# Two-layer forward pass: gated mixer, forgetting attention, convolutional feed-forward

A Trainium2 kernel in raw Bass, and a series of changes to it. Each change is traced through the code, then its result is given.

The kernel runs 256 tokens through an even mixer layer, an odd attention layer, a feed-forward block after each, and a final norm. The sync engine streams weight pieces into the four slots of `raw`; the scalar engine writes each piece's float32r high part to `wh` (the vector engine that of the first piece's first half), the vector engine writes the remainder to `wl`, and the tensor engine multiplies both into the PSUM tensors `psT` and `psA`. Activations are turned by transposes into `psT` (into `psA` for `n == 3` of `s` 1 and 3) and split the same way into `H`, with the high part in columns `0:TOK` and the low part in `TOK:`. Every engine has its own program, and counting semaphores such as `s_high`, `s_low`, `s_used`, `s_turn` and `s_turned` order them. The first weight piece and the first chunk of `x` are handled in halves, with their own semaphores, so that the products can start early.

## The inputs

The reference program's inputs, by name, type and shape:

~~~text
x: float32 [1, 256, 2048]
norm_mix_g: float32 [2, 2048]
norm_ffn_g: float32 [2, 2048]
final_norm_g: float32 [2048]
w_in_even: float32 [1, 2048, 3072]
ln_v_g: float32 [1, 4, 256]
ln_v_b: float32 [1, 4, 256]
w_spatial: float32 [1, 4, 128, 128]
b_spatial: float32 [1, 4, 128]
w_pool: float32 [1, 4, 256, 256]
pool_scale: float32 [1, 1024]
w_out_even: float32 [1, 2048, 2048]
w_in_odd: float32 [1, 2048, 6160]
b_forget: float32 [1, 16]
w_out_odd: float32 [1, 2048, 2048]
w_up: float32 [2, 2048, 11264]
conv_w: float32 [2, 3, 11264]
conv_b: float32 [2, 11264]
w_down: float32 [2, 5632, 2048]
~~~

## The kernel

This version passes the check below. Parts that the changes do not touch are left out, as marked.

~~~python
from contextlib import ExitStack
import concourse.bass as bass
from concourse import mybir
ALU = mybir.AluOpType
ACT = mybir.ActivationFunctionType
F32 = mybir.dt.float32
F32R = mybir.dt.float32r
AX_X = mybir.AxisListType.X
P = 128
RING = 4
LEAD = 3
PIECE = 2048
KC = 16
TOK = 256
EPS = 1e-6
MASKED = -3.0e38
def at(const, step=0, r=0):
    return const if isinstance(r, int) and r == 0 else r * step + const
def value(eng, expr):
    return expr if isinstance(expr, int) else eng.snap(expr)
def build(nc, x_in, norm_mix_g, norm_ffn_g, final_norm_g, w_in_even, ln_v_g, ln_v_b, w_spatial,
          b_spatial, w_pool, pool_scale, w_out_even, w_in_odd, b_forget, w_out_odd, w_up, conv_w,
          conv_b, w_down, out, c_dram):
    D = x_in.shape[2]
    FF = w_down.shape[1]
    HEADS = b_forget.shape[1]
    FT = FF // P
    GROUP = 4
    NG = FT // GROUP
    AW = D // 2
    AG = ln_v_g.shape[1]
    GD = AW // AG
    assert (D, FF, GD, HEADS) == (2048, 5632, 256, 16) and x_in.shape[1] == TOK
    N_V0 = 0
    N_POOL = 8
    N_U = [(16, 17), (18, 20), (21, 22), (23, 24)]
    N_WPOOL = 19
    N_GATE = [20, 21, 22, 24]
    N_OUT0 = 25
    N_FFN = [41, 41 + 132 + 64]
    N_MIX1 = N_FFN[0] + 12 * NG
    N_OUT1 = N_MIX1 + 48
    N_END = N_FFN[1] + 12 * NG
# ... lines 44 to 46 left out
    Q_POOL, Q_U, Q_WPOOL = 0, [4, 9, 10, 11], 5
    Q_FFN = [12, 12 + 4 * NG + 16]
    Q_MIX1 = 12 + 4 * NG
    A_OUT0, A_FFN, A_OUT1 = 0, [4, 4 + 4 * NG + 4], 4 + 4 * NG
    def by_rows(w):
        return w.rearrange("(k p) n -> p k n", p=P)
    GAIN = [0, 2 * KC, KC, 3 * KC]
    X_READY = [0, A_OUT0, A_FFN[0] + 4 * (NG - 1), A_OUT1, A_FFN[1] + 4 * (NG - 1)]
    Q_READY = [0, Q_FFN[0], Q_MIX1, Q_FFN[1], Q_FFN[1] + 4 * NG]
    FFN_LINKS, HEAD_LINKS = 4, 8
    W_IN0, W_OUT0, W_IN1, W_OUT1 = (by_rows(w[0]) for w in (w_in_even, w_out_even, w_in_odd, w_out_odd))
    W_UP = [by_rows(w_up[l]) for l in range(2)]
    W_DOWN = [by_rows(w_down[l]) for l in range(2)]
    W_POOL = w_pool[0].rearrange("g (k p) n -> p (g k) n", p=P)
    X_IN = x_in[0].rearrange("(t p) d -> p t d", p=P)
    OUT = out[0].rearrange("(t p) d -> p t d", p=P)
    with ExitStack() as ctx:
        def sb(name, shape, dt=F32):
            return ctx.enter_context(nc.sbuf_tensor(name, shape, dt))
        def sem(name):
            return ctx.enter_context(nc.semaphore(name))
        psT = ctx.enter_context(nc.psum_tensor("ps_turned", [P, 4, 512], F32))
        psA = ctx.enter_context(nc.psum_tensor("ps_straight", [P, 4, 512], F32))
        x = sb("x", [P, 2, D])
        H = sb("h_split", [P, KC, 2 * TOK], F32R)
        Y = sb("y_split", [P, KC, 2 * TOK], F32R)
        raw = sb("w_raw", [P, RING, PIECE])
        wh = sb("w_high", [P, RING, PIECE], F32R)
        wl = sb("w_low", [P, RING, PIECE], F32R)
        wf_split = sb("wf_split", [P, KC, 2 * HEADS], F32R)
        cols = sb("feature_columns", [P, 88])
        taps = sb("conv_columns", [P, 2, 4, 2 * FT])
# ... lines 79 to 81 left out
        diag = sb("diag", [P, 2, P])
        small = sb("small", [P, 160])
        causal = sb("causal", [P, P])
        work = sb("work", [P, 5760])
        ssq = small[:, 0:8].rearrange("p (t n) -> p t n", t=2)
        ms, sd, rr, nt = (small[:, 8 + 2 * i:10 + 2 * i] for i in range(4))
        rstd = small[:, 16:18]
        vsum, vmu, vsq, vvar, vsd, vrr, vnt = (small[:, 24 + 8 * i:32 + 8 * i] for i in range(7))
        rmax, nmax, rsum, rinv = (small[:, 80 + 2 * i:82 + 2 * i] for i in range(4))
        cq = small[:, 88:120].rearrange("p (t h) -> p t h", t=2)
        inv_count = small[:, 120:136]
        both_parts = small[0:2 * HEADS, 136:136 + HEADS]
        spare = work[:, 3584:4096].rearrange("p (m t) -> p m t", m=2)
        z = work[:, 0:2048].rearrange("p (t d) -> p t d", t=2)
        rows = work[0:88, 5184:5312]
        conv_rows = work[0:2 * FT, 2048:3072].rearrange("p (l j c) -> p l j c", l=2, j=4)
        WT = work[:, 2048:2560].rearrange("p (g t) -> p g t", g=AG)
        WTsum = work[:, 2560:3072].rearrange("p (g t) -> p g t", g=AG)
        bs = work[:, 3072:3584].rearrange("p (g t) -> p g t", g=AG)
        pp, pa, pb = (work[:, 4096 + 544 * i:4640 + 544 * i].rearrange("p (m t) -> p m t", m=2) for i in range(3))
        w_sp = work[:, 4640:5152].rearrange("p (g s) -> p g s", g=AG)
# ... lines 103 to 121 left out
        final_g = work[:, 0:2048]
        scaled = raw[:, 0:2, :]
        s_raw = [sem(f"raw_landed{i}") for i in range(RING)]
        s_x = [sem(f"x_landed{i}") for i in range(4)]
        s_gains = sem("mixer_gains_landed")
        s_rows = sem("rows_landed")
        s_conv = sem("conv_rows_landed")
        s_sp = sem("spatial_landed")
        s_bs = sem("spatial_bias_landed")
        s_wf = sem("forget_weights_landed")
        s_fg = sem("final_gain_landed")
        s_high = sem("high_ready")
        s_x_a = sem("first_half_of_x_chunk0_landed")
        s_raw_a = sem("first_half_of_piece0_landed")
        s_high_a = sem("first_half_of_piece0_high")
        s_turn_a = sem("first_half_of_chunk0_turned")
        s_turned_a = sem("first_half_of_chunk0_h_ready")
        s_low = sem("low_ready")
        s_used = sem("piece_used")
        s_const = sem("constants_ready")
        s_vec = sem("vectors_turned")
        s_cols = sem("columns_ready")
        s_spT = sem("spatial_turned")
        s_WT = sem("spatial_weights_ready")
        s_wsum = sem("spatial_sums_done")
        s_wsr = sem("spatial_sums_read")
        s_wp = sem("pool_product_done")
        s_turn = sem("x_turned")
        s_turn_hi = sem("turned_high")
        s_turned = sem("h_ready")
        s_sq = sem("squares_summed")
        s_ms = sem("mean_square_ready")
# ... lines 154 to 215 left out
        s_fin1 = sem("scalar_part_ready")
        s_out = sem("out_stored")
        s_vc = sem("vector_chain")
        s_ac = sem("scalar_chain")
        def quad(w, q, c):
            return w[:, 4 * q:4 * q + 4, 512 * c:512 * c + 512]
        def half(w, k, c):
            return w[:, 8 * k:8 * k + 8, c:c + 256]
        def turned_bank(s, n, kk):
            ps, b = (psA, 0) if n == 3 and s in (1, 3) else (psT, 2 * (n % 2))
            return ps[:, b + kk // 2, TOK * (kk % 2):TOK * (kk % 2) + TOK]
        block = ctx.enter_context(nc.Block())
        @block.sync
        def _(sp):
            def load(c, src, r=0):
                if not (isinstance(r, int) and c < RING):
                    sp.wait_ge(s_low, at(c - RING + 1, 12, r))
                kk = src.shape[1]
                sp.dma_start(raw[:, c % RING, :].rearrange("p (k n) -> p k n", k=kk), src)\
                    .then_inc(s_raw[c % RING], 16)
            for c in range(2):
                for q in range(4):
                    if c == 0 and q == 0:
                        piece0 = raw[:, 0, :].rearrange("p (k n) -> p k n", k=4)
                        src = quad(W_IN0, 0, 2)
                        sp.dma_start(x[:, :, 0:256], X_IN[:, :, 0:256]).then_inc(s_x_a, 16)
                        sp.dma_start(x[:, :, 256:512], X_IN[:, :, 256:512]).then_inc(s_x[0], 16)
                        sp.dma_start(piece0[:, 0:2, :], src[:, 0:2, :]).then_inc(s_raw_a, 16)
                        sp.dma_start(piece0[:, 2:4, :], src[:, 2:4, :]).then_inc(s_raw[0], 16)
                        continue
                    if c == 0:
                        sp.dma_start(x[:, :, 512 * q:512 * q + 512], X_IN[:, :, 512 * q:512 * q + 512])\
                            .then_inc(s_x[q], 16)
                    load(N_V0 + 4 * c + q, quad(W_IN0, q, 2 + c))
                if c == 0:
                    sp.dma_start(rows[32:64, :], norm_ffn_g.rearrange("l (m p) -> (l m) p", p=P)).then_inc(s_rows, 16)
                    sp.dma_start(rows[64:72, :], pool_scale[0].rearrange("(m p) -> m p", p=P)).then_inc(s_rows, 16)
                    sp.dma_start(rows[72:80, :], ln_v_g[0].rearrange("g (m p) -> (g m) p", p=P)).then_inc(s_rows, 16)
                    sp.dma_start(rows[80:88, :], ln_v_b[0].rearrange("g (m p) -> (g m) p", p=P)).then_inc(s_rows, 16)
                    for l in range(2):
                        sp.dma_start(conv_rows[:, l, 0:3, :], conv_w[l].rearrange("j (m p) -> m j p", p=P)).then_inc(s_conv, 16)
                        sp.dma_start(conv_rows[:, l, 3, :], conv_b[l].rearrange("(m p) -> m p", p=P)).then_inc(s_conv, 16)
                    sp.dma_start(w_sp, w_spatial[0].rearrange("g t s -> t g s")).then_inc(s_sp, 16)
                    sp.dma_start(bs, b_spatial[0:1, :, :].to_broadcast([P, AG, P])).then_inc(s_bs, 16)
            for j in range(4):
                for k in range(2):
# ... lines 262 to 269 left out
            def load_ffn(l):
                B = N_FFN[l]
                def panels(c, g, pair, r=0):
                    for j, first in enumerate((0, FF)):
                        for k in range(2):
                            col = value(sp, at(512 * g + 256 * pair + first, 512, r))
                            load(c + 2 * j + k, W_UP[l][:, 8 * k:8 * k + 8, bass.ds(col, 256)], r)
                def down(c, g, r=0):
                    row = value(sp, at(4 * g, 4, r))
                    for n in range(4):
                        load(c + n, W_DOWN[l][:, bass.ds(row, 4), 512 * n:512 * n + 512], r)
# ... lines 281 to 308 left out
            for t in range(2):
                for h in range(2):
                    sp.wait_ge(s_fin0, 2 * t + h + 1)
                    sp.dma_start(OUT[:, t, 640 * h:640 * h + 640], scaled[:, t, 640 * h:640 * h + 640]).then_inc(s_out, 16)
            sp.wait_ge(s_out, 96)
        @block.gpsimd
        def _(pool):
# ... lines 316 to 353 left out
        def _(a):
            def fenced(ins, s, count):
                ins.then_inc(s, 1)
                a.wait_ge(s, count)
            chain = [0]
            def link(ins):
                chain[0] += 1
                fenced(ins, s_ac, chain[0])
            def high(c, r=0):
                s = c % RING
                if isinstance(r, int) and c >= N_END:
                    return
                a.wait_ge(s_raw[s], at(16 * (c // RING + 1), 16 * 12 // RING, r))
                if not (isinstance(r, int) and c < RING):
                    a.wait_ge(s_used, at(c - RING + 1, 12, r))
                a.activation(wh[:, s, :], raw[:, s, :], ACT.Copy).then_inc(s_high, 1)
            def copy_low_half(q, slot, c, r=0, bank=None):
                if c is not None:
                    a.wait_ge(s_used, at(c + 1, 12, r))
                if not (isinstance(r, int) and q == 0):
                    a.wait_ge(s_added, at(q, 4, r))
                src = psT[:, 2 * slot:2 * slot + 2, TOK:] if bank is None else psA[:, bank:bank + 2, TOK:]
                fenced(a.activation(spare, src, ACT.Copy), s_spare, at(q + 1, 4, r))
            def squares(s, n):
                if s == 0:
                    a.wait_ge(s_x[n], 16)
                    if n == 0:
                        a.wait_ge(s_x_a, 16)
                else:
                    a.wait_ge(s_xadd, X_READY[s] + n + 1)
                    if n == 0:
                        a.wait_ge(s_added, Q_READY[s])
                for t in range(2):
                    ins = a.activation(spare.rearrange("p m t -> p (m t)"), x[:, t, 512 * n:512 * n + 512], ACT.Square,
                                       accum_out=ssq[:, t, n:n + 1])
                    if t == 0:
                        link(ins)
                fenced(ins, s_sq, 4 * s + n + 1)
            def turned_high(s, n):
                if s == 0 and n == 0:
                    a.wait_ge(s_turn_a, 1)
                else:
                    a.wait_ge(s_turn, 4 * s + n + 1)
                for kk in range(4):
                    k = 4 * n + kk
                    if s == 0 and n == 0 and kk == 2:
                        a.wait_ge(s_turn, 1)
                    ins = a.activation(H[:, k, 0:TOK], turned_bank(s, n, kk),
                                       ACT.Copy, scale=cols[:, GAIN[s] + k:GAIN[s] + k + 1])
                    if kk % 2:
                        fenced(ins, s_turn_hi, 8 * s + 2 * n + kk // 2 + 1)
            def root(s):
                a.wait_ge(s_ms, s + 1)
                fenced(a.activation(sd, ms, ACT.Sqrt), s_sd, s + 1)
            a.dma_start(rows[0:32, :], norm_mix_g.rearrange("l (m p) -> (l m) p", p=P)).then_inc(s_gains, 16)
            a.wait_ge(s_const, 3)
            link(a.activation(small[:, 136:152], ones[:, 0:16], ACT.Square))
            a.wait_ge(s_cols, 1)
            turned_high(0, 0)
            a.wait_ge(s_raw[0], 16)
            a.activation(wh[:, 0, PIECE // 2:], raw[:, 0, PIECE // 2:], ACT.Copy).then_inc(s_high, 1)
            squares(0, 0)
            for n in range(1, 4):
                turned_high(0, n)
                if n < LEAD:
                    high(n)
            def gelu_v(c):
                a.wait_ge(s_used, N_V0 + 4 * c + 4)
                if c == 0:
                    a.wait_ge(s_diag, 1)
# ... lines 424 to 439 left out
            def pooled_high(j):
                a.wait_ge(s_p, j + 1)
                fenced(a.activation(Y[:, 2 * j:2 * j + 2, 0:TOK], pa[:, :, 16:], ACT.Copy), s_phi, j + 1)
            def yb_high(j):
                a.wait_ge(s_added, Q_WPOOL + j + 1)
                for m in range(2):
                    i = 2 * j + m
                    ins = a.activation(Y[:, 8 + i, 0:TOK], wp_sum[j % 2][:, m, :], ACT.Copy, scale=cols[:, 64 + i:65 + i])
                fenced(ins, s_ybhi, j + 1)
            def gelu_u(j):
                a.wait_ge(s_u, j + 1)
                fenced(a.activation(ub, ub, ACT.Gelu), s_gelu, j + 1)
            def ya_high(j):
                a.wait_ge(s_ya, j + 1)
                if j == 0:
                    a.wait_ge(s_used, N_WPOOL + 1)
                fenced(a.activation(Y[:, 2 * j:2 * j + 2, 0:TOK], ub, ACT.Copy), s_yahi, j + 1)
            for n in range(N_OUT0 + 16):
# ... lines 458 to 506 left out
            def silu(l, pair, g, r=0):
                q = 44 * l + 4 * g + 2 * pair
                a.wait_ge(s_conved, at(q + 1, 4, r))
                fenced(a.activation(cc[0], cc[0], ACT.Silu), s_silu, at(q // 2 + 1, 2, r))
            def act_high(l, pair, g, free, r=0, to=0):
                i = 22 * l + 2 * g + pair
                a.wait_ge(s_act, at(i + 1, 2, r))
                a.wait_ge(s_used, at(free + 1, 12, r))
                y = 4 * to + 2 * pair
                fenced(a.activation(Y[:, y:y + 2, 0:TOK], act, ACT.Copy), s_acthi, at(i + 1, 2, r))
# ... lines 517 to 588 left out
            def head_exp(hh, r=0):
                a.wait_ge(s_mx, at(hh + 1, 4, r))
                a.activation(probs[:, 0:P], probs[:, 0:P], ACT.Exp, bias=nmax[:, 0:1], accum_out=rsum[:, 0:1])
                fenced(a.activation(probs[:, P:3 * P], probs[:, P:3 * P], ACT.Exp, bias=nmax[:, 1:2],
                                    accum_out=rsum[:, 1:2]), s_exp, at(hh + 1, 4, r))
            def head_probsT(hh, bank, r=0):
                a.wait_ge(s_pt, at(hh + 1, 4, r))
                if not (isinstance(r, int) and hh == 0):
                    a.wait_ge(s_att, at(hh, 4, r))
                fenced(a.activation(probsT, bank[:, 0:3 * P], ACT.Copy), s_ptc, at(hh + 1, 4, r))
            def head_high(hh, bank, r=0):
                a.wait_ge(s_att, at(hh + 1, 4, r))
                fenced(a.activation(Y[:, bass.ds(at(hh, 4, r), 1), 0:TOK].rearrange("p a t -> p (a t)"), bank[:, 0:TOK],
                                    ACT.Copy), s_atthi, at(hh + 1, 4, r))
            def heads_of_group(first, r=0):
                c = N_MIX1 + 12 * first
                for k in range(12):
# ... lines 606 to 627 left out
                    if k == 5:
                        a.wait_ge(s_used, at(c + 4, 12, r))
                        if first == 0:
                            a.wait_ge(s_rstd, 3)
# ... lines 632 to 664 left out
            def last_square(t, n):
                i = 4 * t + n
                a.wait_ge(s_xlast, i + 1)
                fenced(a.activation(spare.rearrange("p m t -> p (m t)"), x[:, t, 512 * n:512 * n + 512], ACT.Square,
                                    accum_out=ssq[:, t, n:n + 1]), s_sqlast, i + 1)
            def last_root(t):
                a.wait_ge(s_mslast, t + 1)
                fenced(a.activation(sd[:, t:t + 1], ms[:, t:t + 1], ACT.Sqrt), s_sdlast, t + 1)
            def finish(t):
                a.wait_ge(s_final, t + 1)
                fenced(a.activation(scaled[:, t, 1280:D], scaled[:, t, 1280:D], ACT.Copy, scale=rstd[:, t:t + 1]),
                       s_fin1, t + 1)
                a.dma_start(OUT[:, t, 1280:D], scaled[:, t, 1280:D]).then_inc(s_out, 16)
# ... lines 678 to 687 left out
        def _(ve):
            def fenced(ins, s, count):
                ins.then_inc(s, 1)
                ve.wait_ge(s, count)
            chain = {"n": 0, "r": 0, "step": 0}
            def link(ins):
                chain["n"] += 1
                fenced(ins, s_vc, at(chain["n"], chain["step"], chain["r"]))
            def low(c, r=0):
                if isinstance(r, int) and c >= N_END:
                    return
                s = c % RING
                ve.wait_ge(s_high, at(c + 1, 12, r))
                if not (isinstance(r, int) and c < RING):
                    ve.wait_ge(s_used, at(c - RING + 1, 12, r))
                ve.tensor_tensor(wl[:, s, :], raw[:, s, :], wh[:, s, :].bitcast(F32), ALU.subtract).then_inc(s_low, 1)
            def add_halves(to, q, slot, r=0, bank=None):
                ve.wait_ge(s_spare, at(q + 1, 4, r))
                src = psT[:, 2 * slot:2 * slot + 2, 0:TOK] if bank is None else psA[:, bank:bank + 2, 0:TOK]
                fenced(ve.tensor_tensor(to, src, spare, ALU.add), s_added, at(q + 1, 4, r))
            def per_token(ap, factor):
                return ve.tensor_tensor(ap, ap, factor.unsqueeze(1).to_broadcast([P, 2, TOK]), ALU.mult)
            def split_low(y, src, high_done, count, signal):
                ve.wait_ge(high_done, count)
                fenced(ve.tensor_tensor(Y[:, y:y + 2, TOK:], src, Y[:, y:y + 2, 0:TOK].bitcast(F32), ALU.subtract),
                       signal, count)
            def turned_low(s, n):
                for kk in range(4):
                    k = 4 * n + kk
                    if kk % 2 == 0:
                        ve.wait_ge(s_turn_hi, 8 * s + 2 * n + kk // 2 + 1)
                    ins = ve.scalar_tensor_tensor(
                        out=H[:, k, TOK:], in0=turned_bank(s, n, kk),
                        scalar=cols[:, GAIN[s] + k:GAIN[s] + k + 1], in1=H[:, k, 0:TOK].bitcast(F32),
                        op0=ALU.mult, op1=ALU.subtract)
                    if s == 0 and n == 0 and kk == 1:
                        ins.then_inc(s_turned_a, 1)
                        ve.wait_ge(s_raw_a, 16)
                        fenced(ve.tensor_copy(wh[:, 0, 0:PIECE // 2], raw[:, 0, 0:PIECE // 2]), s_high_a, 1)
                fenced(ins, s_turned, 4 * s + n + 1)
            def add_to_x(i, n, c, r=0):
                ve.wait_ge(s_used, at(c + 1, 12, r))
                for t in range(2):
                    xc = x[:, t, 512 * n:512 * n + 512]
                    ins = ve.tensor_tensor(xc, xc, psA[:, 2 * (i % 2) + t, :], ALU.add)
                fenced(ins, s_xadd, at(i + 1, 4, r))
            def mean_square(s):
                ve.wait_ge(s_sq, 4 * s + 4)
                link(ve.tensor_reduce(ms, ssq, AX_X, ALU.add))
                fenced(ve.tensor_scalar(ms, ms, 1.0 / D, EPS, ALU.mult, ALU.add), s_ms, s + 1)
# ... lines 738 to 747 left out
            def spread_rstd(s):
                ve.wait_ge(s_sd, s + 1)
                refined_rsqrt(rstd, ms, sd, rr, nt)
                for t in range(2):
                    ins = ve.tensor_scalar(diag[:, t, :], ident[:, :], rstd[:, t:t + 1], None, ALU.mult)
                fenced(ins, s_diag, s + 1)
            def take_rstd(s):
                ve.wait_ge(s_bc, s + 1)
                bank = psA[:, 3, :] if s else psT[:, 1, :]
                fenced(ve.tensor_copy(rstdT[:, :], bank[:, 0:TOK]), s_rstd, s + 1)
# ... lines 758 to 773 left out
            def pool_windows(j):
                W = 2 << j
# ... lines 776 to 792 left out
            def yb_low(j):
                ve.wait_ge(s_ybhi, j + 1)
                for m in range(2):
                    i = 2 * j + m
                    ins = ve.scalar_tensor_tensor(out=Y[:, 8 + i, TOK:], in0=wp_sum[j % 2][:, m, :], scalar=cols[:, 64 + i:65 + i],
                                                  in1=Y[:, 8 + i, 0:TOK].bitcast(F32), op0=ALU.mult, op1=ALU.subtract)
                fenced(ins, s_yblo, j + 1)
            def u_ready(j):
                add_halves(ub, Q_U[j], j % 2)
                fenced(per_token(ub, rstdT[:, :]), s_u, j + 1)
# ... lines 803 to 874 left out
            def take_up(l, j, g, r=0):
                q = Q_FFN[l] + 4 * g + j
                add_halves(up[:, :, 2:], q, j % 2, r)
                fenced(per_token(up[:, :, 2:], rstdT[:, :]), s_up, at(44 * l + 4 * g + j + 1, 4, r))
# ... lines 879 to 890 left out
            def product(l, pair, g, r=0):
                i = 22 * l + 2 * g + pair
                ve.wait_ge(s_silu, at(i + 1, 2, r))
                fenced(ve.tensor_tensor(act, cc[0], cc[1], ALU.mult), s_act, at(i + 1, 2, r))
            def act_low(l, pair, g, r=0, to=0):
                i, y = 22 * l + 2 * g + pair, 4 * to + 2 * pair
                ve.wait_ge(s_acthi, at(i + 1, 2, r))
                fenced(ve.tensor_tensor(Y[:, y:y + 2, TOK:], act, Y[:, y:y + 2, 0:TOK].bitcast(F32), ALU.subtract),
                       s_actlo, at(i + 1, 2, r))
# ... lines 900 to 971 left out
            def take_qk(j, first, r=0):
                q = Q_MIX1 + 4 * first + j
                buf = qk[j // 2][j % 2]
                add_halves(buf, q, j % 2, r)
                fenced(per_token(buf, rstdT[:, :] if j % 2 else q_rstdT), s_qk, at(4 * first + j + 1, 4, r))
# ... lines 977 to 990 left out
            def head_probs(hh, r=0):
                ve.wait_ge(s_exp, at(hh + 1, 4, r))
                link(ve.reciprocal(rinv, rsum))
                ve.tensor_scalar(probs[:, 0:P], probs[:, 0:P], rinv[:, 0:1], None, ALU.mult)
                fenced(ve.tensor_scalar(probs[:, P:3 * P], probs[:, P:3 * P], rinv[:, 1:2], None, ALU.mult),
                       s_pr, at(hh + 1, 4, r))
            def head_low(hh, bank, r=0):
                ve.wait_ge(s_atthi, at(hh + 1, 4, r))
                y = bass.ds(at(hh, 4, r), 1)
                fenced(ve.tensor_tensor(Y[:, y, TOK:].rearrange("p a t -> p (a t)"), bank[:, 0:TOK],
                                        Y[:, y, 0:TOK].rearrange("p a t -> p (a t)").bitcast(F32), ALU.subtract),
                       s_attlo, at(hh + 1, 4, r))
# ... lines 1003 to 1073 left out
            def last_mean_square(t):
                ve.wait_ge(s_sqlast, 4 * t + 4)
                link(ve.tensor_reduce(ms[:, t:t + 1], ssq[:, t, :], AX_X, ALU.add))
                fenced(ve.tensor_scalar(ms[:, t:t + 1], ms[:, t:t + 1], 1.0 / D, EPS, ALU.mult, ALU.add), s_mslast, t + 1)
            def finish(t):
                one = slice(t, t + 1)
                ve.wait_ge(s_sdlast, t + 1)
                refined_rsqrt(rstd[:, one], ms[:, one], sd[:, one], rr[:, one], nt[:, one], last=s_final, count=t + 1)
                for h in range(2):
                    part = scaled[:, t, 640 * h:640 * h + 640]
                    ve.tensor_scalar(part, part, rstd[:, one], None, ALU.mult).then_inc(s_fin0, 1)
# ... lines 1085 to 1090 left out
                last_add(1, n)
            last_mean_square(1)
            finish(1)
        @block.tensor
        def _(pe):
            def turned_half(c, k, slot, acts, r=0):
                s = c % RING
                hi = wh[:, s, :].rearrange("p (k n) -> p k n", k=8)
                lo = wl[:, s, :].rearrange("p (k n) -> p k n", k=8)
                pe.wait_ge(s_high, at(c + 1, 12, r))
                for m in range(2):
                    for kk in range(8):
                        K = 8 * k + kk
                        pe.matmul(psT[:, 2 * slot + m, :], hi[:, kk, P * m:P * m + P], acts[:, K, :], start=(K == 0),
                                  stop=False, skip_group_check=True)
                pe.wait_ge(s_low, at(c + 1, 12, r))
                for m in range(2):
                    for kk in range(8):
                        K = 8 * k + kk
                        ins = pe.matmul(psT[:, 2 * slot + m, TOK:], lo[:, kk, P * m:P * m + P], acts[:, K, 0:TOK],
                                        start=False, stop=(K == KC - 1), skip_group_check=True)
                ins.then_inc(s_used, 1)
            def turned_panel(c, slot, acts, r=0):
                for k in range(2):
                    hi = wh[:, (c + k) % RING, :].rearrange("p (k n) -> p k n", k=8)
                    pe.wait_ge(s_high, at(c + k + 1, 12, r))
                    for m in range(2):
                        for kk in range(8):
                            K = 8 * k + kk
                            pe.matmul(psT[:, 2 * slot + m, :], hi[:, kk, P * m:P * m + P], acts[:, K, :],
                                      start=(K == 0), stop=False, skip_group_check=True)
                for k in range(2):
                    lo = wl[:, (c + k) % RING, :].rearrange("p (k n) -> p k n", k=8)
                    pe.wait_ge(s_low, at(c + k + 1, 12, r))
                    for m in range(2):
                        for kk in range(8):
                            K = 8 * k + kk
                            ins = pe.matmul(psT[:, 2 * slot + m, TOK:], lo[:, kk, P * m:P * m + P], acts[:, K, 0:TOK],
                                            start=False, stop=(K == KC - 1), skip_group_check=True)
                    ins.then_inc(s_used, 1)
            def straight_quad(c, slot, acts, k0, first, last, r=0):
                s = c % RING
                hi = wh[:, s, :].rearrange("p (k n) -> p k n", k=4)
                lo = wl[:, s, :].rearrange("p (k n) -> p k n", k=4)
                def product(t, kk, weights, al, begin, end):
                    a0 = P * t + (TOK if al else 0)
                    return pe.matmul(psA[:, 2 * slot + t, :], acts[:, k0 + kk, a0:a0 + P], weights[:, kk, :],
                                     start=begin, stop=end)
                pe.wait_ge(s_high, at(c + 1, 12, r))
                for t in range(2):
                    for kk in range(4):
                        product(t, kk, hi, False, first and kk == 0, False)
                        product(t, kk, hi, True, False, False)
                pe.wait_ge(s_low, at(c + 1, 12, r))
                for t in range(2):
                    for kk in range(4):
                        ins = product(t, kk, lo, False, False, last and kk == 3)
                ins.then_inc(s_used, 1)
            def transpose_x(s, n):
                if n < 2:
                    if s:
                        pe.wait_ge(s_added, Q_READY[s])
                        if s == 3:
                            pe.wait_ge(s_attlo, HEADS)
                else:
                    pe.wait_ge(s_turned, 4 * s + n - 1)
                if s:
                    pe.wait_ge(s_xadd, X_READY[s] + n + 1)
                else:
                    pe.wait_ge(s_x_a if n == 0 else s_x[n], 16)
                for kk in range(4):
                    if s == 0 and n == 0 and kk == 2:
                        ins.then_inc(s_turn_a, 1)
                        pe.wait_ge(s_x[0], 16)
                    for t in range(2):
                        ins = pe.transpose(turned_bank(s, n, kk)[:, P * t:P * t + P],
                                           x[:, t, 512 * n + P * kk:512 * n + P * kk + P], ident[:, :])
                ins.then_inc(s_turn, 1)
            def spread(s):
                pe.wait_ge(s_diag, s + 1)
                bank = psA[:, 3, :] if s else psT[:, 1, :]
                for t in range(2):
                    ins = pe.matmul(bank[:, P * t:P * t + P], ones[:, :], diag[:, t, :], start=(t == 0), stop=True,
                                    skip_group_check=True)
                ins.then_inc(s_bc, 1)
            def warm(count):
                for _ in range(count):
                    pe.matmul(psA[:, 3, 0:P], ident[:, :], ones[:, :], start=True, stop=True)
            def first_quad():
                hi = wh[:, 0, :].rearrange("p (k n) -> p k n", k=4)
                lo = wl[:, 0, :].rearrange("p (k n) -> p k n", k=4)
                for kk in range(4):
                    if kk == 0:
                        pe.wait_ge(s_turned_a, 1)
                        pe.wait_ge(s_high_a, 1)
                    if kk == 2:
                        transpose_x(0, 1)
                        pe.wait_ge(s_turned, 1)
                        pe.wait_ge(s_high, 1)
                    for t in range(2):
                        for al in (0, TOK):
                            pe.matmul(psA[:, t, :], H[:, kk, al + P * t:al + P * t + P], hi[:, kk, :],
                                      start=(kk == 0 and al == 0), stop=False)
                pe.wait_ge(s_low, 1)
                for t in range(2):
                    for kk in range(4):
                        ins = pe.matmul(psA[:, t, :], H[:, kk, P * t:P * t + P], lo[:, kk, :], start=False, stop=False)
                ins.then_inc(s_used, 1)
            pe.wait_ge(s_const, 3)
            warm(6)
            pe.wait_ge(s_gains, 16)
            pe.transpose(psA[:, 2, 0:32], rows[0:32, :], ident[0:32, 0:32]).then_inc(s_vec, 1)
            transpose_x(0, 0)
            warm(5)
            for c in range(2):
                for q in range(4):
                    n = N_V0 + 4 * c + q
                    if n == 0:
                        first_quad()
                    else:
                        if c == 0:
                            pe.wait_ge(s_turned, q + 1)
                        straight_quad(n, c, H, 4 * q, q == 0, q == 3)
                    if n in (0, 1):
                        transpose_x(0, n + 2)
                    if n == 3:
                        pe.wait_ge(s_rows, 16 * 4)
                        pe.transpose(psT[:, 2, 8 * FT:8 * FT + 88], rows, ident[0:88, 0:88])
                        pe.wait_ge(s_conv, 16 * 4)
                        for l in range(2):
                            for j in range(4):
                                ins = pe.transpose(psT[:, 2 + l, 2 * FT * j:2 * FT * j + 2 * FT], conv_rows[:, l, j, :],
                                                   ident[0:2 * FT, 0:2 * FT])
                            ins.then_inc(s_vec, 1)
                        pe.wait_ge(s_sp, 16)
                        for g in range(AG):
                            ins = pe.transpose(psT[:, 0, P * g:P * g + P], w_sp[:, g, :], ident[:, :])
                        ins.then_inc(s_spT, 1)
                    if n == 4:
# ... lines 1230 to 1240 left out
            def pool_product(g):
# ... lines 1242 to 1244 left out
                if g == 0:
                    pe.wait_ge(s_low, N_WPOOL + 1)
                    pe.wait_ge(s_z, 2)
                if g >= 2:
                    pe.wait_ge(s_added, Q_WPOOL + g - 1)
                pe.wait_ge(s_plo, g + 1)
                for m in range(2):
                    bank = psA[:, 2 * (g % 2) + m, :]
                    for kk in range(2):
                        K = 2 * g + kk
                        pe.matmul(bank, hi[:, K, P * m:P * m + P], Y[:, K, :], start=(kk == 0), stop=False,
                                  skip_group_check=True)
                        ins = pe.matmul(bank[:, TOK:], lo[:, K, P * m:P * m + P], Y[:, K, 0:TOK], start=False,
                                        stop=(kk == 1), skip_group_check=True)
                ins.then_inc(s_wp if g < 3 else s_used, 1)
            for j in range(4):
                for k in range(2):
# ... lines 1262 to 1267 left out
                if j == 1:
                    pe.wait_ge(s_zn, 1)
                    pe.wait_ge(s_added, Q_WPOOL + 4)
                    for g in range(AG):
                        for m in range(2):
                            for b in range(2):
                                c0 = TOK * m + P * b
                                ins = pe.matmul(psA[:, g, c0:c0 + P], z[:, b, GD * g + P * m:GD * g + P * m + P],
                                                WT[:, g, :], start=(c0 == 0), stop=True, skip_group_check=True)
                    ins.then_inc(s_gate, 1)
            for n, (c, q) in enumerate(OUT0_ORDER):
# ... lines 1279 to 1282 left out
                if c == 0:
                    pe.wait_ge(s_yblo if q >= 2 else s_yalo, 2 * (q % 2) + 2)
                straight_quad(N_OUT0 + n, c % 2, Y, 4 * q, n % 4 == 0, n % 4 == 3)
                if n in (4, 8, 12):
                    transpose_x(1, n // 4 - 1)
            def panel(l, g, j, c, r=0):
                q = Q_FFN[l] + 4 * g + j
                if g or j >= 2 or not isinstance(r, int):
                    pe.wait_ge(s_added, at(q - 1, 4, r))
                turned_panel(c, j % 2, H, r)
            def down(l, g, c, r=0, frm=0, transposes=False):
                if frm:
                    pe.wait_ge(s_actlo, 22 * l + 2 * g + 2)
                else:
                    pe.wait_ge(s_actlo, at(22 * l + 2 * g + 2, 2, r))
                for n in range(4):
                    i = A_FFN[l] + 4 * g + n
                    pe.wait_ge(s_xadd, at(i - 1, 4, r))
                    straight_quad(c + n, n % 2, Y, 4 * frm, True, True, r)
                    if transposes and n >= 1:
                        transpose_x(2, n - 1)
            def last_down(c):
                pe.wait_ge(s_actlo, 4 * NG)
                pe.wait_ge(s_added, Q_FFN[1] + 4 * NG)
                for t in range(2):
                    for n in range(4):
                        if t == 0 and n % 2 == 0:
                            pe.wait_ge(s_xadd, A_FFN[1] + 4 * (NG - 2) + 3 + n // 2)
                        bank, s = (psT if t else psA)[:, n, :], (c + n) % RING
                        hi = wh[:, s, :].rearrange("p (k n) -> p k n", k=4)
                        lo = wl[:, s, :].rearrange("p (k n) -> p k n", k=4)
                        if t == 0:
                            pe.wait_ge(s_high, c + n + 1)
                        for kk in range(4):
                            a0 = P * t
                            pe.matmul(bank, Y[:, 4 + kk, a0:a0 + P], hi[:, kk, :], start=(kk == 0), stop=False)
                            pe.matmul(bank, Y[:, 4 + kk, TOK + a0:TOK + a0 + P], hi[:, kk, :], start=False, stop=False)
                        if t == 0:
                            pe.wait_ge(s_low, c + n + 1)
                        for kk in range(4):
                            ins = pe.matmul(bank, Y[:, 4 + kk, P * t:P * t + P], lo[:, kk, :], start=False, stop=(kk == 3))
                        ins.then_inc(s_last, 1)
            def ffn(l):
                B, s = N_FFN[l], 1 + 2 * l
                pe.wait_ge(s_turned, 4 * s + 3)
                turned_half(B, 0, 0, H)
                transpose_x(s, 3)
                turned_half(B + 1, 0, 1, H)
                pe.wait_ge(s_turned, 4 * s + 4)
                turned_half(B + 2, 1, 0, H)
                spread(s)
# ... lines 1334 to 1351 left out
            def scores(hh, bank, group, r=0):
# ... lines 1353 to 1361 left out
                pe.matmul(bank[:, P:3 * P], qT[:, m, P:TOK], kT[:, m, :], start=False, stop=True,
                          skip_group_check=True).then_inc(s_sc, 1)
            def turn_probs(hh, bank, r=0):
                pe.wait_ge(s_pr, at(hh + 1, 4, r))
                if not (isinstance(r, int) and hh == 0):
                    pe.wait_ge(s_attlo, at(hh, 4, r))
                for b in range(3):
                    ins = pe.transpose(bank[:, P * b:P * b + P], probs[:, P * b:P * b + P], ident[:, :])
                ins.then_inc(s_pt, 1)
            def attend(hh, bank, group, r=0):
# ... lines 1372 to 1376 left out
                pe.matmul(bank[:, P:TOK], v[:, 1, f:f + P], probsT[:, TOK:3 * P], start=False, stop=True,
                          skip_group_check=True).then_inc(s_att, 1)
            def forget_sums():
                pe.wait_ge(s_wfs, 2)
                pe.wait_ge(s_turned, 12)
                for k in range(KC):
                    ins = pe.matmul(psA[0:2 * HEADS, 2, :], wf_split[:, k, :], H[:, k, :], start=(k == 0),
                                    stop=(k == KC - 1))
                ins.then_inc(s_f, 1)
# ... lines 1386 to 1395 left out
            def cumulate():
# ... lines 1397 to 1404 left out
                pe.matmul(r1, lf[:, 0, :], ones[:, :], start=True, stop=False)
                pe.matmul(r1, lf[:, 1, :], tri, start=False, stop=True).then_inc(s_c, 1)
            SB, AB = psA[:, 2, :], psA[:, 3, :]
            def heads_of_group(first, r=0):
                c, hh = N_MIX1 + 12 * first, 4 * first
                for k in range(12):
                    if k < 4:
                        if first == 0:
                            pe.wait_ge(s_turned, 8 + k + 1)
                            if k == 0:
                                pe.wait_ge(s_xadd, A_FFN[0] + 4 * NG - 1)
# ... lines 1416 to 1418 left out
                    else:
                        j = (k - 4) // 2
                        q = Q_MIX1 + 4 * first + j
                        if k % 2 == 0:
                            if first or j >= 2:
                                pe.wait_ge(s_added, at(q - 1, 4, r))
                            else:
                                pe.wait_ge(s_turned, 12)
                        turned_half(c + k, k % 2, j % 2, H, r)
                    if first == 0 and k == 0:
# ... lines 1429 to 1474 left out
NAMES = ["x", "norm_mix_g", "norm_ffn_g", "final_norm_g", "w_in_even", "ln_v_g", "ln_v_b", "w_spatial", "b_spatial",
         "w_pool", "pool_scale", "w_out_even", "w_in_odd", "b_forget", "w_out_odd", "w_up", "conv_w", "conv_b", "w_down"]
def kernel(**inputs):
# ... lines 1478 to 1482 left out
    for name in NAMES:
        a = np.ascontiguousarray(inputs[name])
        arrays[f"in_{name}"] = a
        args.append(nc.dram_tensor(f"in_{name}", a.shape, mybir.dt.from_np(a.dtype), kind="ExternalInput").ap())
    result = nc.dram_tensor("result", arrays["in_x"].shape, F32, kind="ExternalOutput").ap()
    c_dram = nc.dram_tensor("c_rows", (arrays["in_b_forget"].shape[1], arrays["in_x"].shape[1]), F32,
# ... lines 1489 to 1493 left out
~~~

## The check

Each version is built for the chip and then run in the instruction-level simulator with its race detector on. The run must end, and the outputs must be finite and agree with the reference within bounds. A version can fail by a data race (a PSUM bank conflict among them), a semaphore race, a deadlock, NaN or inf, wrong values, a read of memory that it has not written, or a refusal by the build. The simulator fills memory that was never written with NaN and refuses most reads of bytes that still belong to an earlier tile.

## Change 1, to the kernel above

~~~diff
--- before.py
+++ after.py
@@ -133,9 +133,11 @@
         s_high = sem("high_ready")
         s_x_a = sem("first_half_of_x_chunk0_landed")
         s_raw_a = sem("first_half_of_piece0_landed")
-        s_high_a = sem("first_half_of_piece0_high")
-        s_turn_a = sem("first_half_of_chunk0_turned")
-        s_turned_a = sem("first_half_of_chunk0_h_ready")
+        s_high_a = sem("first_quarter_of_piece0_high")
+        s_high_b = sem("middle_quarters_of_piece0_high")
+        s_turn_a = sem("first_quarters_of_chunk0_turned")
+        s_turn_hi_a = sem("first_quarter_of_chunk0_high")
+        s_turned_a = sem("first_quarters_of_chunk0_h_ready")
         s_low = sem("low_ready")
         s_used = sem("piece_used")
         s_const = sem("constants_ready")
@@ -222,6 +224,8 @@
         def half(w, k, c):
             return w[:, 8 * k:8 * k + 8, c:c + 256]
         def turned_bank(s, n, kk):
+            if s == 0 and n == 0:
+                return psT[:, kk, 0:TOK]
             ps, b = (psA, 0) if n == 3 and s in (1, 3) else (psT, 2 * (n % 2))
             return ps[:, b + kk // 2, TOK * (kk % 2):TOK * (kk % 2) + TOK]
         block = ctx.enter_context(nc.Block())
@@ -239,8 +243,8 @@
                         piece0 = raw[:, 0, :].rearrange("p (k n) -> p k n", k=4)
                         src = quad(W_IN0, 0, 2)
                         sp.dma_start(x[:, :, 0:256], X_IN[:, :, 0:256]).then_inc(s_x_a, 16)
+                        sp.dma_start(piece0[:, 0:2, :], src[:, 0:2, :]).then_inc(s_raw_a, 16)
                         sp.dma_start(x[:, :, 256:512], X_IN[:, :, 256:512]).then_inc(s_x[0], 16)
-                        sp.dma_start(piece0[:, 0:2, :], src[:, 0:2, :]).then_inc(s_raw_a, 16)
                         sp.dma_start(piece0[:, 2:4, :], src[:, 2:4, :]).then_inc(s_raw[0], 16)
                         continue
                     if c == 0:
@@ -400,6 +404,8 @@
                         a.wait_ge(s_turn, 1)
                     ins = a.activation(H[:, k, 0:TOK], turned_bank(s, n, kk),
                                        ACT.Copy, scale=cols[:, GAIN[s] + k:GAIN[s] + k + 1])
+                    if s == 0 and n == 0 and kk == 0:
+                        ins.then_inc(s_turn_hi_a, 1)
                     if kk % 2:
                         fenced(ins, s_turn_hi, 8 * s + 2 * n + kk // 2 + 1)
             def root(s):
@@ -411,7 +417,7 @@
             a.wait_ge(s_cols, 1)
             turned_high(0, 0)
             a.wait_ge(s_raw[0], 16)
-            a.activation(wh[:, 0, PIECE // 2:], raw[:, 0, PIECE // 2:], ACT.Copy).then_inc(s_high, 1)
+            a.activation(wh[:, 0, 1536:], raw[:, 0, 1536:], ACT.Copy).then_inc(s_high, 1)
             squares(0, 0)
             for n in range(1, 4):
                 turned_high(0, n)
@@ -714,16 +720,24 @@
             def turned_low(s, n):
                 for kk in range(4):
                     k = 4 * n + kk
-                    if kk % 2 == 0:
+                    if s == 0 and n == 0 and kk < 2:
+                        if kk == 0:
+                            ve.wait_ge(s_turn_hi_a, 1)
+                        else:
+                            ve.wait_ge(s_turn_hi, 1)
+                    elif kk % 2 == 0:
                         ve.wait_ge(s_turn_hi, 8 * s + 2 * n + kk // 2 + 1)
                     ins = ve.scalar_tensor_tensor(
                         out=H[:, k, TOK:], in0=turned_bank(s, n, kk),
                         scalar=cols[:, GAIN[s] + k:GAIN[s] + k + 1], in1=H[:, k, 0:TOK].bitcast(F32),
                         op0=ALU.mult, op1=ALU.subtract)
+                    if s == 0 and n == 0 and kk < 2:
+                        ins.then_inc(s_turned_a, 1)
                     if s == 0 and n == 0 and kk == 1:
-                        ins.then_inc(s_turned_a, 1)
                         ve.wait_ge(s_raw_a, 16)
-                        fenced(ve.tensor_copy(wh[:, 0, 0:PIECE // 2], raw[:, 0, 0:PIECE // 2]), s_high_a, 1)
+                        fenced(ve.tensor_copy(wh[:, 0, 512:1024], raw[:, 0, 512:1024]), s_high_b, 1)
+                        ve.wait_ge(s_raw[0], 16)
+                        fenced(ve.tensor_copy(wh[:, 0, 1024:1536], raw[:, 0, 1024:1536]), s_high_b, 2)
                 fenced(ins, s_turned, 4 * s + n + 1)
             def add_to_x(i, n, c, r=0):
                 ve.wait_ge(s_used, at(c + 1, 12, r))
@@ -1159,8 +1173,10 @@
                 else:
                     pe.wait_ge(s_x_a if n == 0 else s_x[n], 16)
                 for kk in range(4):
+                    if s == 0 and n == 0 and kk in (1, 2):
+                        ins.then_inc(s_turn_a, 1)
                     if s == 0 and n == 0 and kk == 2:
-                        ins.then_inc(s_turn_a, 1)
+                        warm(6)
                         pe.wait_ge(s_x[0], 16)
                     for t in range(2):
                         ins = pe.transpose(turned_bank(s, n, kk)[:, P * t:P * t + P],
@@ -1183,9 +1199,14 @@
                     if kk == 0:
                         pe.wait_ge(s_turned_a, 1)
                         pe.wait_ge(s_high_a, 1)
+                    if kk == 1:
+                        pe.wait_ge(s_turned_a, 2)
+                        pe.wait_ge(s_high_b, 1)
                     if kk == 2:
+                        pe.wait_ge(s_turned, 1)
+                        pe.wait_ge(s_high_b, 2)
+                    if kk == 3:
                         transpose_x(0, 1)
-                        pe.wait_ge(s_turned, 1)
                         pe.wait_ge(s_high, 1)
                     for t in range(2):
                         for al in (0, TOK):
@@ -1201,7 +1222,6 @@
             pe.wait_ge(s_gains, 16)
             pe.transpose(psA[:, 2, 0:32], rows[0:32, :], ident[0:32, 0:32]).then_inc(s_vec, 1)
             transpose_x(0, 0)
-            warm(5)
             for c in range(2):
                 for q in range(4):
                     n = N_V0 + 4 * c + q
~~~

The change cuts the first chunk's start-up into quarters, with new semaphores, a `psT` bank per quarter, a reordered `piece0` load and redivided copies into `wh[:, 0]`. Two things are to be checked: whether `turned_high` reads each bank of `psT` only after the transposes into it are signalled, and whether every part of `wh[:, 0]` is written and every semaphore `first_quad` awaits reaches its count.

`transpose_x(0, 0)` raises `s_turn_a` twice: `if s == 0 and n == 0 and kk in (1, 2):` ties the first increment to the second transpose of `kk` 0 and the other to that of `kk` 1. `turned_bank` puts these quarters in banks 0 and 1 of `psT`. `turned_high(0, 0)` has one wait for them, `a.wait_ge(s_turn_a, 1)`; its next wait on the tensor engine stands at `kk == 2`.

Count 1 therefore covers bank 0 alone. The scalar engine goes on to `kk` 1 and reads `psT[:, 1, 0:TOK]` while the two transposes into bank 1 can still be running, and no line orders that pair. The Trainium skill, "PSUM — Partial Sum Buffer", calls two engines in one bank and quadrant at once a collision, reads included.

In `wh[:, 0]` the vector copies cover columns 512 to 1535 and the scalar copy those from 1536. Columns 0 to 511 have lost their writer, and `s_high_a` its increment, so `pe.wait_ge(s_high_a, 1)` is a second fault. It stands in `first_quad`, behind the transposes, and the unordered read needs nothing from there, so the read is met first.

Verdict: it fails with a data race.

Result: the version failed with a data race.

~~~text
PsumBankConflict: PSUM bank conflict (core 0): Activation READ(ps_turned) and the earlier PE WRITE(ps_turned) both use PSUM bank 1, partitions 0-31, and nothing orders them: the earlier instruction is PE instruction #11 and engine Activation is only synchronized with PE instructions through #9. Two engines may not access one 2048-byte PSUM bank within the same 32-partition quadrant at the same time, reads included and whether or not their bytes overlap (here partitions 0-127 on PE and 0-127 on Activation): the bank is one single-ported RAM per partition and the hardware does not arbitrate. On trn2 the NEFF runs to completion and NRT reports TRAINIUM_NC_ERROR_TYPE_PSUM_COLLISION (NRT_EXEC_COMPLETED_WITH_ERR, code 1004), a colliding read can return corrupted data and a colliding Activation or DVE write is mostly dropped; measured for every pairing of a PE write, an Activation read or write and a DVE read or write in one block, clean across quadrants and across banks. Order the two with a semaphore wait, or put them on different banks. (neuron-cc's scheduler fences such pairs, in a pass concourse does not run; Tile serializes the accesses to each PSUM bank.)
[cut]
~~~

## Change 2, to the kernel above

This one passes the check and is taken as given; some later changes start from it.

~~~diff
--- before.py
+++ after.py
@@ -133,9 +133,11 @@
         s_high = sem("high_ready")
         s_x_a = sem("first_half_of_x_chunk0_landed")
         s_raw_a = sem("first_half_of_piece0_landed")
-        s_high_a = sem("first_half_of_piece0_high")
-        s_turn_a = sem("first_half_of_chunk0_turned")
-        s_turned_a = sem("first_half_of_chunk0_h_ready")
+        s_high_a = sem("first_quarter_of_piece0_high")
+        s_high_b = sem("middle_quarters_of_piece0_high")
+        s_turn_a = sem("first_quarters_of_chunk0_turned")
+        s_turn_hi_a = sem("first_quarter_of_chunk0_high")
+        s_turned_a = sem("first_quarters_of_chunk0_h_ready")
         s_low = sem("low_ready")
         s_used = sem("piece_used")
         s_const = sem("constants_ready")
~~~

## Change 3, on top of change 2

~~~diff
--- before.py
+++ after.py
@@ -398,7 +398,11 @@
                     a.wait_ge(s_turn, 4 * s + n + 1)
                 for kk in range(4):
                     k = 4 * n + kk
+                    if s == 0 and n == 0 and kk == 1:
+                        a.wait_ge(s_turn_a, 2)
                     if s == 0 and n == 0 and kk == 2:
+                        a.wait_ge(s_raw_a, 16)
+                        a.activation(wh[:, 0, 0:512], raw[:, 0, 0:512], ACT.Copy).then_inc(s_high_a, 1)
                         a.wait_ge(s_turn, 1)
                     ins = a.activation(H[:, k, 0:TOK], turned_bank(s, n, kk),
                                        ACT.Copy, scale=cols[:, GAIN[s] + k:GAIN[s] + k + 1])
@@ -716,7 +720,12 @@
             def turned_low(s, n):
                 for kk in range(4):
                     k = 4 * n + kk
-                    if kk % 2 == 0:
+                    if s == 0 and n == 0 and kk < 2:
+                        if kk == 0:
+                            ve.wait_ge(s_turn_hi_a, 1)
+                        else:
+                            ve.wait_ge(s_turn_hi, 1)
+                    elif kk % 2 == 0:
                         ve.wait_ge(s_turn_hi, 8 * s + 2 * n + kk // 2 + 1)
                     ins = ve.scalar_tensor_tensor(
                         out=H[:, k, TOK:], in0=turned_bank(s, n, kk),
@@ -1161,8 +1170,10 @@
                 else:
                     pe.wait_ge(s_x_a if n == 0 else s_x[n], 16)
                 for kk in range(4):
+                    if s == 0 and n == 0 and kk in (1, 2):
+                        ins.then_inc(s_turn_a, 1)
                     if s == 0 and n == 0 and kk == 2:
-                        ins.then_inc(s_turn_a, 1)
+                        warm(6)
                         pe.wait_ge(s_x[0], 16)
                     for t in range(2):
                         ins = pe.transpose(turned_bank(s, n, kk)[:, P * t:P * t + P],
@@ -1185,9 +1196,14 @@
                     if kk == 0:
                         pe.wait_ge(s_turned_a, 1)
                         pe.wait_ge(s_high_a, 1)
+                    if kk == 1:
+                        pe.wait_ge(s_turned_a, 2)
+                        pe.wait_ge(s_high_b, 1)
                     if kk == 2:
+                        pe.wait_ge(s_turned, 1)
+                        pe.wait_ge(s_high_b, 2)
+                    if kk == 3:
                         transpose_x(0, 1)
-                        pe.wait_ge(s_turned, 1)
                         pe.wait_ge(s_high, 1)
                     for t in range(2):
                         for al in (0, TOK):
@@ -1203,7 +1219,6 @@
             pe.wait_ge(s_gains, 16)
             pe.transpose(psA[:, 2, 0:32], rows[0:32, :], ident[0:32, 0:32]).then_inc(s_vec, 1)
             transpose_x(0, 0)
-            warm(5)
             for c in range(2):
                 for q in range(4):
                     n = N_V0 + 4 * c + q
~~~

The change adds a scalar copy of `wh[:, 0, 0:512]`, moves warm-up matmuls into `transpose_x`, and makes `turned_high`, `turned_low` and `first_quad` wait by quarters. Two things are to be checked: whether `s_turn_hi_a`, `s_turned_a` and `s_high_b` are raised to the counts awaited, and whether the scalar and vector copies into `wh[:, 0]` are ordered against each other and their readers.

No line of this version raises `s_turn_hi_a` or `s_high_b`, and `s_turned_a` has a single increment, at `kk == 1`, against a wait for 2. These waits cannot be met. The scalar copy into `wh[:, 0, 0:512]` and the vector copy into `wh[:, 0, 0:PIECE // 2]` overlap in 512 columns with no wait between them, and both raise `s_high_a`. Both places are faulty, but the vector copy stands behind `ve.wait_ge(s_turn_hi_a, 1)`, and `first_quad` behind `transpose_x(0, 0)`.

An earlier step breaks. `s_turn_a` now reaches 1 with the second transpose of `kk` 0, and the tensor engine continues with `kk` 1. `turned_bank` still gives `kk` 0 columns 0 to 255 and `kk` 1 columns 256 to 511 of the same `psT` bank 0.

`turned_high` passes `a.wait_ge(s_turn_a, 1)` and reads the first half while transposes write the second; its wait for 2 comes only after that read. The Trainium skill, "PSUM — Partial Sum Buffer", makes disjoint columns no protection: the bank and quadrant collide. This read needs none of the missing increments, so it is met first.

Verdict: it fails with a data race.

Result: the version failed with a data race.

~~~text
PsumBankConflict: PSUM bank conflict (core 0): Activation READ(ps_turned) and the earlier PE WRITE(ps_turned) both use PSUM bank 0, partitions 0-31, and nothing orders them: the earlier instruction is PE instruction #11 and engine Activation is only synchronized with PE instructions through #9. Two engines may not access one 2048-byte PSUM bank within the same 32-partition quadrant at the same time, reads included and whether or not their bytes overlap (here partitions 0-127 on PE and 0-127 on Activation): the bank is one single-ported RAM per partition and the hardware does not arbitrate. On trn2 the NEFF runs to completion and NRT reports TRAINIUM_NC_ERROR_TYPE_PSUM_COLLISION (NRT_EXEC_COMPLETED_WITH_ERR, code 1004), a colliding read can return corrupted data and a colliding Activation or DVE write is mostly dropped; measured for every pairing of a PE write, an Activation read or write and a DVE read or write in one block, clean across quadrants and across banks. Order the two with a semaphore wait, or put them on different banks. (neuron-cc's scheduler fences such pairs, in a pass concourse does not run; Tile serializes the accesses to each PSUM bank.)
[cut]
~~~

## Change 4, on top of change 2

~~~diff
--- before.py
+++ after.py
@@ -224,6 +224,8 @@
         def half(w, k, c):
             return w[:, 8 * k:8 * k + 8, c:c + 256]
         def turned_bank(s, n, kk):
+            if s == 0 and n == 0:
+                return psT[:, kk, 0:TOK]
             ps, b = (psA, 0) if n == 3 and s in (1, 3) else (psT, 2 * (n % 2))
             return ps[:, b + kk // 2, TOK * (kk % 2):TOK * (kk % 2) + TOK]
         block = ctx.enter_context(nc.Block())
@@ -241,8 +243,8 @@
                         piece0 = raw[:, 0, :].rearrange("p (k n) -> p k n", k=4)
                         src = quad(W_IN0, 0, 2)
                         sp.dma_start(x[:, :, 0:256], X_IN[:, :, 0:256]).then_inc(s_x_a, 16)
+                        sp.dma_start(piece0[:, 0:2, :], src[:, 0:2, :]).then_inc(s_raw_a, 16)
                         sp.dma_start(x[:, :, 256:512], X_IN[:, :, 256:512]).then_inc(s_x[0], 16)
-                        sp.dma_start(piece0[:, 0:2, :], src[:, 0:2, :]).then_inc(s_raw_a, 16)
                         sp.dma_start(piece0[:, 2:4, :], src[:, 2:4, :]).then_inc(s_raw[0], 16)
                         continue
                     if c == 0:
@@ -398,10 +400,16 @@
                     a.wait_ge(s_turn, 4 * s + n + 1)
                 for kk in range(4):
                     k = 4 * n + kk
+                    if s == 0 and n == 0 and kk == 1:
+                        a.wait_ge(s_turn_a, 2)
                     if s == 0 and n == 0 and kk == 2:
+                        a.wait_ge(s_raw_a, 16)
+                        a.activation(wh[:, 0, 0:512], raw[:, 0, 0:512], ACT.Copy).then_inc(s_high_a, 1)
                         a.wait_ge(s_turn, 1)
                     ins = a.activation(H[:, k, 0:TOK], turned_bank(s, n, kk),
                                        ACT.Copy, scale=cols[:, GAIN[s] + k:GAIN[s] + k + 1])
+                    if s == 0 and n == 0 and kk == 0:
+                        ins.then_inc(s_turn_hi_a, 1)
                     if kk % 2:
                         fenced(ins, s_turn_hi, 8 * s + 2 * n + kk // 2 + 1)
             def root(s):
@@ -413,7 +421,7 @@
             a.wait_ge(s_cols, 1)
             turned_high(0, 0)
             a.wait_ge(s_raw[0], 16)
-            a.activation(wh[:, 0, PIECE // 2:], raw[:, 0, PIECE // 2:], ACT.Copy).then_inc(s_high, 1)
+            a.activation(wh[:, 0, 1536:], raw[:, 0, 1536:], ACT.Copy).then_inc(s_high, 1)
             squares(0, 0)
             for n in range(1, 4):
                 turned_high(0, n)
@@ -722,10 +730,13 @@
                         out=H[:, k, TOK:], in0=turned_bank(s, n, kk),
                         scalar=cols[:, GAIN[s] + k:GAIN[s] + k + 1], in1=H[:, k, 0:TOK].bitcast(F32),
                         op0=ALU.mult, op1=ALU.subtract)
+                    if s == 0 and n == 0 and kk < 2:
+                        ins.then_inc(s_turned_a, 1)
                     if s == 0 and n == 0 and kk == 1:
-                        ins.then_inc(s_turned_a, 1)
                         ve.wait_ge(s_raw_a, 16)
-                        fenced(ve.tensor_copy(wh[:, 0, 0:PIECE // 2], raw[:, 0, 0:PIECE // 2]), s_high_a, 1)
+                        fenced(ve.tensor_copy(wh[:, 0, 512:1024], raw[:, 0, 512:1024]), s_high_b, 1)
+                        ve.wait_ge(s_raw[0], 16)
+                        fenced(ve.tensor_copy(wh[:, 0, 1024:1536], raw[:, 0, 1024:1536]), s_high_b, 2)
                 fenced(ins, s_turned, 4 * s + n + 1)
             def add_to_x(i, n, c, r=0):
                 ve.wait_ge(s_used, at(c + 1, 12, r))
@@ -1161,8 +1172,10 @@
                 else:
                     pe.wait_ge(s_x_a if n == 0 else s_x[n], 16)
                 for kk in range(4):
+                    if s == 0 and n == 0 and kk in (1, 2):
+                        ins.then_inc(s_turn_a, 1)
                     if s == 0 and n == 0 and kk == 2:
-                        ins.then_inc(s_turn_a, 1)
+                        warm(6)
                         pe.wait_ge(s_x[0], 16)
                     for t in range(2):
                         ins = pe.transpose(turned_bank(s, n, kk)[:, P * t:P * t + P],
@@ -1185,9 +1198,14 @@
                     if kk == 0:
                         pe.wait_ge(s_turned_a, 1)
                         pe.wait_ge(s_high_a, 1)
+                    if kk == 1:
+                        pe.wait_ge(s_turned_a, 2)
+                        pe.wait_ge(s_high_b, 1)
                     if kk == 2:
+                        pe.wait_ge(s_turned, 1)
+                        pe.wait_ge(s_high_b, 2)
+                    if kk == 3:
                         transpose_x(0, 1)
-                        pe.wait_ge(s_turned, 1)
                         pe.wait_ge(s_high, 1)
                     for t in range(2):
                         for al in (0, TOK):
@@ -1203,7 +1221,6 @@
             pe.wait_ge(s_gains, 16)
             pe.transpose(psA[:, 2, 0:32], rows[0:32, :], ident[0:32, 0:32]).then_inc(s_vec, 1)
             transpose_x(0, 0)
-            warm(5)
             for c in range(2):
                 for q in range(4):
                     n = N_V0 + 4 * c + q
~~~

The change processes the first chunk by quarters, with a `psT` bank each, copies into `wh[:, 0]` shared between the scalar and vector engines, and finer waits in `first_quad`. Two things are to be checked: whether `transpose_x(0, 1)` overwrites `psT` only after the first chunk's reads finish, and whether the `turned_low` waits and the `s_turned_a`, `s_high_a` and `s_high_b` counts order every operand without a cycle.

`turned_bank` gives quarter `kk` of the first chunk bank `kk` of `psT`, and `transpose_x(0, 1)` writes banks 2 and 3. In `first_quad` it stands at `kk == 3`, behind the `pe.wait_ge(s_turned, 1)` of `kk == 2`. The vector instruction for `kk` 3 raises that count, and it runs after `s_turn_hi` reached 2, the end of the scalar reads. Both readers have left banks 2 and 3. `transpose_x(0, 2)` returns to banks 0 and 1 behind the same count.

`s_turn_a` gets two increments; the scalar engine awaits 1 before bank 0, 2 before bank 1, and `s_turn` before banks 2 and 3. `turned_low` reads banks 0 and 1 at `s_turn_hi` 1, when the scalar engine has left them, and raises `s_turned_a` to 2.

In `wh[:, 0]`, columns 0 to 511 raise `s_high_a`, the next two 512s take `s_high_b` to 1 and 2, and the last raises `s_high`; `first_quad` awaits each before its `kk`. After the waits for `s_const`, `s_gains` and `s_cols`, which the change leaves alone, this chunk's transposes wait on loads of `x`, the scalar engine on transposes and loads, the vector engine on the scalar engine and loads, so no cycle exists.

Verdict: it passes the check.

Result: the version passed the check.

## Change 5, on top of change 4

~~~diff
--- before.py
+++ after.py
@@ -724,7 +724,12 @@
             def turned_low(s, n):
                 for kk in range(4):
                     k = 4 * n + kk
-                    if kk % 2 == 0:
+                    if s == 0 and n == 0 and kk < 2:
+                        if kk == 0:
+                            ve.wait_ge(s_turn_hi_a, 1)
+                        else:
+                            ve.wait_ge(s_turn_hi, 1)
+                    elif kk % 2 == 0:
                         ve.wait_ge(s_turn_hi, 8 * s + 2 * n + kk // 2 + 1)
                     ins = ve.scalar_tensor_tensor(
                         out=H[:, k, TOK:], in0=turned_bank(s, n, kk),
~~~

The change lets `turned_low` start the first chunk's first quarter on `s_turn_hi_a` and its second on `s_turn_hi`, instead of awaiting `s_turn_hi` once for both. Two things are to be checked: whether `s_turn_hi_a` reaches 1 only after `H[:, 0, 0:TOK]` is written, and whether the earlier vector read of `psT` shares no bank with concurrent scalar reads or tensor writes.

`ins.then_inc(s_turn_hi_a, 1)` is attached to the ACTIVATE for `kk` 0 of the first chunk, the instruction that writes `H[:, 0, 0:TOK]`. It is issued once and the increment fires on its completion, so count 1 means that this high part is in place. The same ACTIVATE follows `a.wait_ge(s_turn_a, 1)`, so the transposes into bank 0 are finished for the vector engine too. Quarter 1 waits for `s_turn_hi` at 1, raised by the ACTIVATE for `kk` 1 after `s_turn_a` reached 2. Quarter 2 falls to the `elif` and waits for 2, which covers quarter 3.

During the earlier vector read of `psT` bank 0, the scalar engine can be reading banks 1 to 3, and the tensor engine can be writing banks 1, 2 or 3, or bank 3 of `psA` in `warm(6)`. During the vector read of bank 1 the scalar engine has finished that bank and goes on to the `wh` copy and banks 2 and 3. New writes to `psT` come with `transpose_x(0, 1)` and `transpose_x(0, 2)`, both behind `s_turned` at 1, which the vector instruction for `kk` 3 raises. No bank is shared.

Verdict: it passes the check.

Result: the version passed the check.
